# A change to a kernel

A Trainium2 kernel in raw Bass. Each change is traced through the code before it is run; then its result is given, and at the end why.

## The inputs

From the reference program:

~~~python
D_MODEL = 2048
BATCH = 1
SEQ = 256
DEPTH = 1
MIX_WIDTH = D_MODEL
DIFF_WIDTH = MIX_WIDTH // 2
MLA_WIDTH = MIX_WIDTH - DIFF_WIDTH
DH_DIFF = 64
DV_DIFF = 2 * DH_DIFF
H_DIFF = DIFF_WIDTH // DV_DIFF
QK_NOPE = 128
QK_ROPE = 64
QK_HEAD = QK_NOPE + QK_ROPE
V_MLA = 128
H_MLA = MLA_WIDTH // V_MLA
Q_LORA = 512
KV_LORA = 256
ROPE_THETA = 10000.0
D_FF = ((8 * D_MODEL + 3 * 256 - 1) // (3 * 256)) * 256
REL_BUCKETS = 32
REL_MAX_DIST = 128
Q_BLOCK = 128
EPS = 1e-6
Q_DIFF_COLS = H_DIFF * 2 * DH_DIFF
K_DIFF_COLS = H_DIFF * 2 * DH_DIFF
V_DIFF_COLS = H_DIFF * DV_DIFF
IN_COLS = Q_DIFF_COLS + K_DIFF_COLS + V_DIFF_COLS + Q_LORA + KV_LORA + QK_ROPE
N_MEM = 256
BRANCH_W = 1024
N_BRANCH = 3
CHUNK = 128
SG_GROUPS = 8
SG_GROUP_W = BRANCH_W // SG_GROUPS
SSM_GROUP_W = 16
SSM_GROUPS = BRANCH_W // SSM_GROUP_W
SSM_STATE = 64
XA_HEADS = 4
XA_HEAD_DIM = BRANCH_W // XA_HEADS
N_IN = 7 * BRANCH_W + N_BRANCH * D_MODEL
DT_MIN = 1e-3
DT_MAX = 1e-1
EIG_CLIP = 1e-4
def setup_inputs(seed=0):
    out = dict(first_inputs(seed))
    for name, value in second_inputs(seed + 1).items():
        if name != "x":
            out[name + "_2"] = value
    return out
def setup_inputs(seed=0):
    import zlib
    import numpy as np
    out = dict(_drawn_inputs(seed))
    spreads = {}
    factors = {'g_norm1': 8.0,
     'g_q_diff': 8.0,
     'g_k_diff': 8.0,
     'lambda_vecs': 8.0,
     'g_subln': 23.774,
     'g_q_a': 8.0,
     'g_kv_a': 8.0,
     'g_q_mla': 8.0,
     'g_k_mla': 8.0,
     'g_norm2': 7.068,
     'mem_norm_g_2': 41.711,
     'sg_ln_g_2': 42.456,
     'sg_ln_b_2': 64.0,
     'ssm_a_re_2': 64.0,
     'ssm_a_im_2': 26.352,
     'ssm_log_dt_2': 27.616,
     'ssm_b_re_2': 35.032,
     'ssm_b_im_2': 37.008,
     'ssm_c_re_2': 36.416,
     'ssm_c_im_2': 37.72,
     'glu_w_2': 27.0,
     'glu_b_2': 64.0,
     'pre_norm_g_2': 4.963,
     'post_norm_g_2': 8.0,
     'sg_w_2': 2.723,
     'sg_b_2': 8.0,
     'ssm_d_2': 8.0}
    for name, (base, spread) in spreads.items():
        noise = np.random.default_rng([zlib.crc32(name.encode()), seed]).standard_normal(out[name].shape)
        drawn = base * np.exp(spread * noise) if base else spread * noise
        out[name] = __import__('jax').numpy.asarray(drawn.astype(out[name].dtype))
    for name, factor in factors.items():
        out[name] = (out[name] * factor).astype(out[name].dtype)
    return out
~~~

## The kernel

This version passes the check below. Parts that the changes do not touch are left out, as marked.

~~~python
from contextlib import ExitStack, contextmanager
import numpy as np
import concourse.bass as bass
from concourse import mybir
F32 = mybir.dt.float32
F32R = mybir.dt.float32r
ALU = mybir.AluOpType
ACT = mybir.ActivationFunctionType
AXX = mybir.AxisListType.X
P = 128
SEQ = 256
TT = SEQ // P
# ... lines 13 to 46 left out
C_Q = ("gaga", "gaga", "gg")
# ... lines 48 to 76 left out
        self.engine, self.name, self.sem = engine, name, link
        self.n = dict.fromkeys(self.SERIES, 0)
        self.i, self.per = None, {}
    def at(self, series, ahead=0):
        v = self.n[series] + ahead
        return v if self.i is None or not self.per.get(series) else self.i * self.per[series] + v
# ... lines 83 to 100 left out
        before = dict(self.n)
# ... lines 102 to 110 left out
def build(nc, t, out):
    ctx = ExitStack()
    with ctx:
# ... lines 114 to 245 left out
        psum = ctx.enter_context(nc.psum_tensor("psum", [P, 8, W], F32))
# ... lines 247 to 252 left out
        raw_used, hi_ready, units_multiplied = sem("raw_used"), sem("hi_ready"), sem("units_multiplied")
# ... lines 254 to 260 left out
        act_link, dve_link, pool_link = sem("act_link"), sem("dve_link"), sem("pool_link")
# ... lines 262 to 264 left out
        mem_scaled, x_scaled, comb_set = sem("mem_scaled"), sem("x_scaled"), sem("comb_set")
# ... lines 266 to 272 left out
        head_out, head_scaled, head_oT, head_high, head_done = (sem("head_" + n) for n in ("out", "scaled", "oT", "high", "done"))
# ... lines 274 to 296 left out
        def _(sp):
# ... lines 298 to 352 left out
            for b in range(3):
                load(C_Q[b], walk("w_q_b", 0, b * W, W))
# ... lines 355 to 357 left out
            for b in range(4):
                if b == 1:
                    sp.wait_ge(head_done, 2 + 16)
# ... lines 361 to 399 left out
        def _(pe):
# ... lines 401 to 409 left out
            pe.sem_inc(head_done, 2)
# ... lines 411 to 580 left out
                        last = pe.transpose(psum[:, bank, j * P:(j + 1) * P], staged[:, s, j, :], ident[:, :])
                    last.then_inc(head_turned, 1)
            def score_first():
                for s, bank in enumerate((0, 5)):
                    pe.wait_ge(head_taken, s + 1)
                    if s == 0:
                        pe.wait_ge(pair_taken[0], (pl.n["block"] + 1) // 2 + 1)
                    for c in range(2):
                        half = slice(64 * c, 64 * c + 64)
                        for a in range(TT):
                            last = pe.matmul(psum[:, bank + c, a * SEQ:(a + 1) * SEQ], stT[half, s, 0, a * P:(a + 1) * P],
                                             stT[half, s, 0, SEQ:2 * SEQ], start=True, stop=True)
                    last.then_inc(head_scored, 1)
            multiply(G8[:3])
            turn_first()
            multiply(G8[:2])
            score_first()
            multiply(G8[:3])
            def turn_weights(s, wgt, done, h):
                pe.wait_ge(done, h)
                for kt in range(2):
                    for i in range(TT):
                        last = pe.transpose(psum[:, 4 * s, kt * SEQ + i * P:kt * SEQ + (i + 1) * P],
                                            wgt[:, i * SEQ + kt * P:i * SEQ + (kt + 1) * P], ident[:, :])
                last.then_inc(head_wT, 1)
            def weigh(s, wT, value, h, bank):
                pe.wait_ge(head_wT_taken, h)
                pe.wait_ge(head_done, h)
                for i in range(TT):
                    for kt in range(2):
                        last = pe.matmul(psum[:, bank, i * P:(i + 1) * P], wT[:, kt * SEQ + i * P:kt * SEQ + (i + 1) * P],
                                         value(kt), start=(kt == 0), stop=(kt == 1))
                last.then_inc(head_out, 1)
            def turn_out(s, scaled, h, bank):
                pe.wait_ge(head_scaled, h)
                for i in range(TT):
                    last = pe.transpose(psum[:, bank, 256 + i * P:256 + (i + 1) * P], scaled[:, i, :], ident[:, :])
                last.then_inc(head_oT, 1)
            def turn_diff(ahead):
                for s in range(2):
                    pe.wait_ge(head_staged, pl.at("head", ahead + s + 1))
                    for j in range(4):
                        last = pe.transpose(psum[:, 4 * s, j * P:(j + 1) * P], staged[:, s, j, :], ident[:, :])
                    last.then_inc(head_turned, 1)
            def score_diff(ahead):
                for s in range(2):
                    pe.wait_ge(head_taken, pl.at("head", ahead + s + 1))
                    pe.wait_ge(head_max, pl.at("head", ahead + s - 1))
                    for c in range(2):
                        half = slice(64 * c, 64 * c + 64)
                        for a in range(TT):
                            last = pe.matmul(psum[:, 4 * s + 1 + c, a * SEQ:(a + 1) * SEQ], stT[half, s, 0, a * P:(a + 1) * P],
                                             stT[half, s, 0, SEQ:2 * SEQ], start=True, stop=True)
                    last.then_inc(head_scored, 1)
            def weigh_diff(i):
                for s in range(2):
                    turn_weights(s, lg[:, s, 0, :], head_mixed, pl.at("head", s + 1))
                for s in range(2):
                    weigh(s, stT[:, s, 1, :], lambda kt: proj[:, kt, i * 256 + 2048 + s * P:i * 256 + 2048 + (s + 1) * P],
                          pl.at("head", s + 1), 4 * s + 3)
            def turn_out_diff():
                for s in range(2):
                    turn_out(s, staged[:, s, 4:6, :], pl.at("head", s + 1), 4 * s + 3)
            def first_latent():
                begin(c_hi, c_lo, 0, 2)
                multiply(C_Q[0])
            multiply(A8)
            pe.wait_ge(pair_taken[0], (pl.n["block"] + 1) // 2 + 1)
            pe.wait_ge(chunks_taken, pl.at("chunk", 2))
            pe.wait_ge(head_max, 2)
            turn_diff(2)
            pe.wait_ge(pair_taken[1], pl.n["block"] // 2 + 1)
            score_diff(2)
            for i in range(HD // 2):
                weigh_diff(i)
                if i < HD // 2 - 2:
                    turn_diff(4)
                elif i == HD // 2 - 1:
                    first_latent()
                turn_out_diff()
                if i < HD // 2 - 2:
                    score_diff(4)
                pl.step("head", 2)
            pe.wait_ge(head_done, pl.at("head", 0))
            for b in range(1, 3):
                begin(c_hi, c_lo, 0, 2)
                multiply(C_Q[b])
            for b in range(4):
                begin(c_hi, c_lo, 4, 1)
                multiply("g")
            banks_free()
            def turn_mla(ahead):
                for s in range(2):
                    pe.wait_ge(head_staged, pl.at("head", ahead + s + 1))
                    for j in range(4):
                        last = pe.transpose(psum[:, 4 * s, j * P:(j + 1) * P], staged[:, s, j, :], ident[:, :])
                    if s:
                        for j in range(4):
                            last = pe.transpose(psum[:, 3, j * P:(j + 1) * P], staged[:, j // 2, 4 + j % 2, :], ident[:, :])
                    last.then_inc(head_turned, 1)
            def score_mla(ahead):
                for s in range(2):
                    pe.wait_ge(head_taken, pl.at("head", ahead + s + 1))
                    if ahead:
                        pe.wait_ge(head_exp, pl.at("head", ahead + s - 1))
                for a in range(TT):
                    to = [psum[:, 4 * s + 2, a * SEQ:(a + 1) * SEQ] for s in range(2)]
                    for s in range(2):
                        part = slice(64 * s, 64 * s + 64)
                        pe.matmul(to[s], turned[part, 0, a * P:(a + 1) * P], turned[part, 0, SEQ:2 * SEQ], start=True, stop=False)
                    for s in range(2):
                        last = pe.matmul(to[s], stT[:, s, 0, a * P:(a + 1) * P], stT[:, s, 0, SEQ:2 * SEQ], start=False, stop=True)
                        if a:
                            last.then_inc(head_scored, 1)
            def weigh_mla(i):
                for s in range(2):
                    turn_weights(s, lg[:, s, 0, :], head_exp, pl.at("head", s + 1))
                for s in range(2):
                    weigh(s, stT[:, s, 1, :], lambda kt: kvm[:, kt, i * 512 + s * 256 + P:i * 512 + (s + 1) * 256],
                          pl.at("head", s + 1), 4 * s + 1)
            def turn_out_mla():
                for s in range(2):
                    turn_out(s, scaled_mla[:, s, :, :], pl.at("head", s + 1), 4 * s + 1)
            def first_out():
                pe.wait_ge(head_exp, pl.at("head", 2))
                multiply(A12)
                begin(x_hi, x_lo, 0, 8)
                multiply("gg")
            turn_mla(0)
            score_mla(0)
            turn_mla(2)
            score_mla(2)
            multiply(A4)
            sum_ada()
            for i in range(HD // 2):
                weigh_mla(i)
                if i < HD // 2 - 2:
                    turn_mla(4)
                elif i == HD // 2 - 1:
                    first_out()
                turn_out_mla()
                if i < HD // 2 - 2:
                    score_mla(4)
                pl.step("head", 2)
            multiply("ggggg")
            pe.wait_ge(head_done, pl.at("head", 0))
            multiply("g")
            for b in range(1, 4):
                begin(x_hi, x_lo, 0, 8)
                multiply(D_SEGS[b])
                if b % 2:
                    sum_ada()
            def turn_hidden(n):
                pe.wait_ge(hidden_set, n)
                turn_all(hid, 4)
            def ffn_body(seg, n=None, last=False):
                begin(x_hi, x_lo, 0, 8)
                multiply(seg)
                multiply(seg)
                if n is not None:
                    turn_hidden(n)
                if last:
                    sum_ada()
                begin(x_hi, x_lo, 0, 8)
                multiply(S0 + S0)
            turn_and_multiply(xn, "ga", lambda u: pe.wait_ge(xn_set, 2 if u < 2 else 4))
            begin(x_hi, x_lo, 0, 8)
# ... lines 748 to 1013 left out
        def _(act):
# ... lines 1015 to 1023 left out
            def split(seg, width=W):
                for kind in seg:
                    if kind == "g":
                        s, r = pl.slot("unit", SLOTS), pl.slot("raw", SLOTS)
                        act.wait_ge(landed[r], pl.landed())
                        act.wait_ge(units_multiplied, pl.at("unit", 1))
                        act.activation(w_hi[:, s, :, 0:width], raw[:, r, :, 0:width], ACT.Copy).then_inc(hi_ready, 1)
                        pl.step("unit")
                    pl.step("raw")
# ... lines 1033 to 1052 left out
            def high_and_split(hi, kinds, scale=None, shift=None):
                for k in range(0, KD, 2):
                    high(hi[:, k:k + 2, :], scale and [scale(k), scale(k + 1)], shift and [shift(k), shift(k + 1)], 4 + k // 2 % 4)
                    split(kinds)
# ... lines 1057 to 1123 left out
            for k in range(0, KD, 2):
                high(x_hi[:, k:k + 2, :], [comb[:, 0, k + j:k + j + 1] for j in range(2)], [mod_cols[:, 0, k + j:k + j + 1] for j in range(2)],
                     4 + k // 2 % 4)
                split("g" if k < 12 else "gg" if k == 12 else "")
# ... lines 1128 to 1140 left out
                    last.then_inc(norm_asked, 1)
                    act.wait_ge(norm_asked, pl.at("norm", 1))
                    pl.step("norm")
            def square_heads(a):
                act.activation(squares[:, a, :], proj[:, a, 0:D], ACT.Square).then_inc(qk_squared, 1)
            def high_latent(k):
                high(c_hi[:, k:k + 2, :], [col("g_q_a", k + j) if k < 4 else col("g_kv_a", k - 4 + j) for j in range(2)])
            def take_weights(s, dst, h):
                act.wait_ge(head_wT, h)
                act.activation(dst, psum[:, 4 * s, :], ACT.Copy).then_inc(head_wT_taken, 1)
            def begin_diff(ahead):
                for s in range(2):
                    act.wait_ge(head_turned, pl.at("head", ahead + s + 1))
                    bank = 4 * s if ahead or s else 7
                    act.activation(stT[:, s, 0, 0:SEQ], psum[:, bank, 0:SEQ], ACT.Identity, scale=col("g_q_diff"))
                    act.activation(stT[:, s, 0, SEQ:2 * SEQ], psum[:, bank, SEQ:2 * SEQ], ACT.Identity,
                                   scale=col("g_k_diff")).then_inc(head_taken, 1)
            def weights_diff(ahead):
                for s in range(2):
                    act.wait_ge(head_max, pl.at("head", ahead + s + 1))
                    for c in range(2):
                        for a in range(TT):
                            e = lg[:, s, c, a * SEQ:(a + 1) * SEQ]
                            k = 2 * c + a
                            last = act.activation(e, e, ACT.Exp, bias=small[:, s, k:k + 1], accum_out=small[:, s, 4 + k:5 + k])
                    last.then_inc(head_exp, 1)
            act.wait_ge(line_out, 16)
            for n in range(1, 8):
                width = in_width(IN_ORDER[n])
                split(S0, width)
                copy_out(cols_of(IN_ORDER[n - 1]), 4, in_width(IN_ORDER[n - 1]))
                if n == 2:
                    evicted()
                    act.wait_ge(ssm_cols_set, 1)
                    square_latent()
                if n == 4:
                    high_latent(0)
                    high_latent(2)
                if n == 6:
                    evicted()
                    square_heads(0)
                    split("gg", width)
                    square_heads(1)
                    split("gg", width)
                    continue
                if n == 7:
                    split("gg", width)
                    begin_diff(0)
                    split("gg", width)
                    weights_diff(0)
                    continue
                split(S0, width)
                if n == 4:
                    high_latent(4)
            copy_out(cols_of(IN_ORDER[7]), 0)
            pl.step("norm", 4)
            all_multiplied()
            def square_out():
                for s in range(2):
                    take_weights(s, stT[:, s, 1, :], pl.at("head", s + 1))
                for s in range(2):
                    act.wait_ge(head_out, pl.at("head", s + 1))
                    for a in range(TT):
                        last = act.activation(staged[:, s, 4 + a, :], psum[:, 4 * s + 3, a * P:(a + 1) * P], ACT.Square,
                                              scale=P ** -0.5, accum_out=stats[:, 5 + s, a:a + 1])
                    last.then_inc(norm_asked, 1)
            def high_diff(i):
                for s in range(2):
                    act.wait_ge(head_oT, pl.at("head", s + 1))
                    pl.link(act.activation(turned[:, s, 0:SEQ], psum[:, 4 * s + 3, 256:512], ACT.Identity, scale=comb[:, 2, 0:1]))
                    act.activation(x_hi[:, i * 2 + s:i * 2 + s + 1, :], turned[:, s, 0:SEQ].unsqueeze(1), ACT.Copy).then_inc(head_high, 1)
            split(A8)
            begin_diff(2)
            for i in range(HD // 2 - 1):
                square_out()
                weights_diff(2)
                high_diff(i)
                if i < HD // 2 - 2:
                    begin_diff(4)
                pl.step("head", 2)
# ... lines 1221 to 1226 stand in the diff
            act.wait_ge(head_done, pl.at("head", 2))
            def square_q(half):
                evicted()
                for a in range(TT):
                    cut = slice(half * 768, (half + 1) * 768)
                    act.activation(squares[:, a, cut], qm[:, a, cut], ACT.Square).then_inc(latent_squared, 1)
                pl.step("norm")
            def square_k(half):
                evicted()
                for a in range(TT):
                    k = kvm[:, a, half * 1024:(half + 1) * 1024].rearrange("p (h n) -> p h n", n=256)[:, :, 0:P]
# ... lines 1238 to 1244 stand in the diff
            copy_out(proj[:, :, 2 * W:3 * W], 1)
            square_q(1)
            for b in range(1, 4):
                split("g")
                copy_out(proj[:, :, (b + 2) * W:(b + 3) * W], 1)
                if b == 2:
                    square_k(0)
            copy_out(proj[:, :, 6 * W:7 * W], 0)
            square_k(1)
            def begin_mla(ahead):
                for s in range(2):
                    act.wait_ge(head_turned, pl.at("head", ahead + s + 1))
                    act.activation(stT[:, s, 0, 0:SEQ], psum[:, 4 * s, 0:SEQ], ACT.Identity, scale=col("g_q_mla"))
                    last = act.activation(stT[:, s, 0, SEQ:2 * SEQ], psum[:, 4 * s, SEQ:2 * SEQ], ACT.Identity, scale=col("g_k_mla"))
                    if s:
                        last = act.activation(turned[:, 0, :], psum[:, 3, :], ACT.Copy)
                    last.then_inc(head_taken, 1)
            def weights_mla(ahead):
                for s in range(2):
                    act.wait_ge(head_max, pl.at("head", ahead + s + 1))
                    for a in range(TT):
                        last = act.activation(lg[:, s, 0, a * SEQ:(a + 1) * SEQ], psum[:, 4 * s + 2, a * SEQ:(a + 1) * SEQ], ACT.Exp,
                                              bias=small[:, s, a:a + 1], scale=SC_MLA, accum_out=small[:, s, 4 + a:5 + a])
                    last.then_inc(head_exp, 1)
            def take_weights_mla():
                for s in range(2):
                    take_weights(s, stT[:, s, 1, :], pl.at("head", s + 1))
            def high_mla(i):
                for s in range(2):
                    act.wait_ge(head_oT, pl.at("head", s + 1))
                    act.activation(x_hi[:, i * 2 + 8 + s:i * 2 + 9 + s, :], psum[:, 4 * s + 1, 256:512].unsqueeze(1),
                                   ACT.Copy).then_inc(head_high, 1)
            begin_mla(0)
            begin_mla(2)
            weights_mla(0)
            for i in range(HD // 2 - 1):
                take_weights_mla()
                weights_mla(2)
                high_mla(i)
                if i < HD // 2 - 2:
                    begin_mla(4)
                pl.step("head", 2)
            split(A4 + A12 + S0)
            take_weights_mla()
            high_mla(HD // 2 - 1)
            pl.step("head", 2)
            def square_block(b, done, to):
                act.wait_ge(x1_block, done)
                for a in range(TT):
                    last = act.activation(to[a], x1[:, a, b * W:(b + 1) * W], ACT.Square, accum_out=part_sums[:, a, b:b + 1])
                pl.link(last)
                act.sem_inc(x1_squared, 1)
            spare = [x1_spare[:, a, :] for a in range(TT)]
            for b in range(4):
                seg = D_SEGS[b]
                split("g" * (seg[:8].count("g") - (4 if b == 0 else 0)))
                if b:
                    square_block(b - 1, b, spare)
                split("g" * seg[8:].count("g"))
            pl.step("block", 4)
            square_block(3, 4, spare)
            pl.step("norm")
            all_multiplied()
            high_and_split(x_hi, "ga", lambda k: comb[:, 1, k:k + 1], lambda k: mod_cols[:, 2, k:k + 1])
            def high_hidden(at):
                for k in range(2):
                    high(f_hi[:, bass.ds(at + 2 * k, 2), :])
            def ffn_body(seg, at=None):
                split(seg + seg + S0)
                if at is not None:
                    high_hidden(at)
                    act.wait_ge(chunks_turned, pl.at("chunk", 0))
                tanh_out(hid[:, :, :], 4)
                split(S0)
            split(S0)
            tanh_out(hid[:, :, :], 4)
            split(S0)
            pl.step("block", 2)
            for b in range(3):
                ffn_body(S1, b * 4)
# ... lines 1325 to 1328 left out
            split(S0 + "gg")
            high_hidden(20)
            split("g" * 42)
# ... lines 1332 to 1339 left out
            def up_to(u):
                split("g" * (first + u + LEAD - pl.n["unit"]))
# ... lines 1342 to 1546 left out
            for b in range(4):
                split("g" * max(0, first + min(F_END + 8 * b + 8 + LEAD, OUT_END) - pl.n["unit"]))
# ... lines 1549 to 1563 left out
        def _(dve):
            pl = Place(dve, "dve", dve_link)
            link = pl.link
            def work(seg, width=W):
                for kind in seg:
                    r = pl.slot("raw", SLOTS)
                    if kind == "g":
                        s = pl.slot("unit", SLOTS)
                        dve.wait_ge(hi_ready, pl.at("unit", 1))
                        dve.tensor_tensor(w_lo[:, s, :, 0:width], raw[:, r, :, 0:width], w_hi[:, s, :, 0:width].bitcast(F32),
                                          ALU.subtract).then_inc(raw_used, 1)
                        pl.step("unit")
                    else:
                        g, k = pl.n["fold"] // KD, pl.n["fold"] % KD
                        to, c = sums_of(g), c_act[:, 2, k:k + 1]
                        if kind == "b":
                            s = pl.slot("ring", RING)
                            src = ring[:, s, :]
                            dve.wait_ge(ring_landed[s], 16 * (pl.n["ring"] // RING + 1))
                            dve.wait_ge(ring_used, pl.at("ring", RING))
                            before = g - 1 if g < BY_RING or g == 9 else g
                        else:
                            src = raw[:, r, :, :].rearrange("p a n -> p (a n)")
                            dve.wait_ge(landed[r], pl.landed())
                            dve.wait_ge(raw_used, pl.at("raw", SLOTS))
                            before = g
                        if k:
                            last = dve.scalar_tensor_tensor(to, src, c, to, ALU.mult, ALU.add)
                        else:
                            if before > 0:
                                dve.wait_ge(ada_summed, before)
                            last = dve.tensor_scalar(to, src, c, None, ALU.mult)
                        pl.step("fold")
                        if kind == "b":
                            last.then_inc(ring_used, 1)
                            pl.step("ring")
                            continue
                        last.then_inc(raw_used, 1)
                    pl.step("raw")
# ... lines 1603 to 1755 left out
                    work(seg[8:12])
                    plain([(mem_kT[:, 2:4, :].rearrange("p k t -> p (k t)"), 0, W)])
                    work(seg[12:])
                    plain([(mem_kT[:, 4:6, :].rearrange("p k t -> p (k t)"), 0, W)])
                    continue
                if n == 7:
                    sum_heads(0)
                    work("gg")
                    sum_heads(1)
                    take_ada(6)
                    work("gg")
                    stage_diff(0, 0)
                    stage_diff(0, 1)
                    work("gg")
                    dve.wait_ge(bias_in, 16 * TT)
                    scores_diff(0, 0, (0,))
                    work("g")
                    scores_diff(0, 0, (1,))
                    work("g")
                    continue
                if n == 2:
                    work(seg[:4], width)
                    plain([(mem_kT[:, 6:8, :].rearrange("p k t -> p (k t)"), 0, W)])
                    work(seg[4:], width)
                    continue
                work(seg[:8], width)
                if n == 3:
                    scale_latent()
                if n == 4:
                    low_all(c_hi[:, 0:4, :], c_lo[:, 0:4, :], 4, True)
                if n in (3, 5):
                    take_ada(4 + (n - 3) // 2)
                work(seg[8:], width)
                if n == 4:
                    low_all(c_hi[:, 4:6, :], c_lo[:, 4:6, :], 2, True)
            pl.step("block", 8)
            def take_out(s, h, from_turned, dst, src):
                dve.wait_ge(head_high, h)
                dve.tensor_tensor(dst, src.unsqueeze(1), from_turned, ALU.subtract).then_inc(head_done, 1)
            def mix_diff(ahead):
                for s in range(2):
                    dve.wait_ge(head_exp, pl.at("head", ahead + s + 1))
                    link(dve.reciprocal(small[:, s, 8:12], small[:, s, 4:8]))
                    link(dve.tensor_scalar(small[:, s, 10:12], small[:, s, 10:12], lam[:, 5:6], None, ALU.mult))
                    for a in range(TT):
                        e = lg[:, s, 0, a * SEQ:(a + 1) * SEQ]
                        last = dve.tensor_scalar(e, e, small[:, s, 8 + a:9 + a], None, ALU.mult)
                    link(last)
                    for a in range(TT):
                        e = lg[:, s, 0, a * SEQ:(a + 1) * SEQ]
                        last = dve.scalar_tensor_tensor(e, lg[:, s, 1, a * SEQ:(a + 1) * SEQ], small[:, s, 10 + a:11 + a], e,
                                                        ALU.mult, ALU.add)
                    last.then_inc(head_mixed, 1)
            def scale_diff():
                for s in range(2):
                    dve.wait_ge(norm_given, pl.at("norm", s + 1))
                    for a in range(TT):
                        last = dve.tensor_scalar(staged[:, s, 4 + a, :], psum[:, 4 * s + 3, a * P:(a + 1) * P],
                                                 stats[:, 5 + s, a:a + 1], None, ALU.mult)
                    last.then_inc(head_scaled, 1)
            def end_diff(i):
                for s in range(2):
                    h = slice(i * 2 + s, i * 2 + s + 1)
                    take_out(s, pl.at("head", s + 1), x_hi[:, h, :].bitcast(F32), x_lo[:, h, :], turned[:, s, 0:SEQ])
                pl.step("norm", 2)
            pl.step("norm", HD // 2)
            for s in range(2):
                stage_diff(0, s, 1)
            work("aa")
            mix_diff(0)
            for i in range(HD // 2 - 1):
                if i < HD // 2 - 2:
                    for s in range(2):
                        stage_diff(i, s, 2)
                work("a")
                scores_diff(i, 2)
                scale_diff()
                work("a")
                mix_diff(2)
                end_diff(i)
# ... lines 1836 to 1841 stand in the diff
                lo, hi = (slice(0, 32),), (slice(32, 64),)
                at = (slice(None),) * (len(x.shape) - 1)
                x1, x2, d1, d2 = x[at + lo], x[at + hi], dst[at + lo], dst[at + hi]
                dve.tensor_tensor(d1, x1, cos, ALU.mult)
                dve.tensor_tensor(d2, x2, cos, ALU.mult)
                link(dve.tensor_tensor(tmp, x2, sin, ALU.mult))
                link(dve.tensor_tensor(d1, d1, tmp, ALU.subtract))
                link(dve.tensor_tensor(tmp, x1, sin, ALU.mult))
                link(dve.tensor_tensor(d2, d2, tmp, ALU.add))
            q4 = qm.rearrange("p a (h n) -> p a h n", n=192)[:, :, :, P:192]
            gain_q = pe_gain[:, 0:1, :].unsqueeze(1).to_broadcast([P, TT, HD // 2, 64])
            wide = [rope[:, n, :, :].unsqueeze(2).to_broadcast([P, TT, HD // 2, 32]) for n in range(2)]
            def stats_of(first, half):
                return head_stats[:, first:first + 16].rearrange("p (a h) -> p a h", a=TT)[:, :, 4 * half:4 * half + 4]
            def sum_q(half):
                dve.wait_ge(latent_squared, 2 * half + 2)
                for a in range(TT):
                    last = dve.tensor_reduce(stats_of(0, half)[:, a, :],
                                             squares[:, a, half * 768:(half + 1) * 768].rearrange("p (h n) -> p h n", n=192), AXX, ALU.add)
                last.then_inc(norm_asked, 1)
            def rotate_q(half):
                heads = slice(4 * half, 4 * half + 4)
                link(dve.tensor_tensor(q4[:, :, heads, :], q4[:, :, heads, :], gain_q, ALU.mult))
                rotate(q_pe[:, :, heads, :], q4[:, :, heads, :], rtmp[:, :, heads, :], wide[0], wide[1])
            def sum_k(half):
                dve.wait_ge(latent_squared, 4 + 2 * half + 2)
                for a in range(TT):
                    last = dve.tensor_reduce(stats_of(16, half)[:, a, :], lg[:, a, half, :].rearrange("p (h n) -> p h n", n=P), AXX, ALU.add)
                link(last)
                for a in range(TT):
# ... lines 1872 to 1878 stand in the diff
            rotate_q(0)
            work("g")
            link(dve.tensor_tensor(k_pe[:, :, :], kpe, kpe, ALU.mult))
            link(dve.tensor_reduce(head_stats[:, 32:34], k_pe[:, :, :], AXX, ALU.add))
            link(dve.tensor_tensor(kpe, kpe, pe_gain[:, 1:2, :].to_broadcast([P, TT, 64]), ALU.mult))
            work("g")
            rotate(k_pe[:, :, :], kpe, rtmp[:, :, 0, :], rope[:, 0, :, :], rope[:, 1, :, :])
            work("g")
            pl.step("block", 7)
            sum_k(0)
            def late_heads():
                sum_q(1)
                sum_k(1)
                rotate_q(1)
            dve.wait_ge(norm_given, pl.at("norm", 2))
            pl.step("norm", 2)
            q_by = head_stats[:, 0:16].rearrange("p (a h) -> p a h", a=TT)
            k_by = head_stats[:, 16:32].rearrange("p (a h) -> p a h", a=TT)
            def finish_scores(h, s, scale):
                dve.wait_ge(head_scored, h)
                link(dve.tensor_reduce(small[:, s, 0:2], psum[:, 4 * s + 2, :].rearrange("p (a k) -> p a k", a=TT), AXX, ALU.max,
                                       negate=True))
                dve.tensor_scalar(small[:, s, 0:2], small[:, s, 0:2], scale, None, ALU.mult).then_inc(head_max, 1)
            def stage_mla(i, ahead):
                for s in range(2):
                    h = i * 2 + ahead + s
                    if s == 0 and h:
                        dve.wait_ge(head_turned, HD + h)
                    hq, hk = q_by[:, :, h:h + 1], k_by[:, :, h:h + 1]
                    dve.tensor_tensor(staged[:, s, 0:2, :], qm[:, :, 192 * h:192 * h + P], hq.to_broadcast([P, TT, P]), ALU.mult)
                    dve.tensor_tensor(staged[:, s, 2:4, :], kvm[:, :, 256 * h:256 * h + P], hk.to_broadcast([P, TT, P]), ALU.mult)
                    part = slice(64 * s, 64 * s + 64)
                    dve.tensor_tensor(staged[:, 0, 4:6, part], q_pe[:, :, h:h + 1, :].rearrange("p a h n -> p a (h n)"),
                                      hq.to_broadcast([P, TT, 64]), ALU.mult)
                    dve.tensor_tensor(staged[:, 1, 4:6, part], k_pe[:, :, :], hk.to_broadcast([P, TT, 64]),
                                      ALU.mult).then_inc(head_staged, 1)
            def max_mla(ahead):
                for s in range(2):
                    work("aa")
                    finish_scores(pl.at("head", ahead + s + 1), s, SC_MLA)
            def sums_mla(ahead):
                for s in range(2):
                    dve.wait_ge(head_exp, pl.at("head", ahead + s + 1))
                    k = 8 + (pl.n["head"] + ahead) // 2 % 2 * 2
                    link(dve.reciprocal(small[:, s, k:k + 2], small[:, s, 4:6]))
            def scale_mla():
                k = 8 + pl.n["head"] // 2 % 2 * 2
                for s in range(2):
                    dve.wait_ge(head_out, pl.at("head", s + 1))
                    for a in range(TT):
                        last = dve.tensor_scalar(scaled_mla[:, s, a, :], psum[:, 4 * s + 1, a * P:(a + 1) * P], small[:, s, k + a:k + a + 1],
                                                 None, ALU.mult)
                    last.then_inc(head_scaled, 1)
            def end_mla(i):
                for s in range(2):
                    h = slice(i * 2 + 8 + s, i * 2 + 9 + s)
                    take_out(s, pl.at("head", s + 1), x_hi[:, h, :].bitcast(F32), x_lo[:, h, :], psum[:, 4 * s + 1, 256:512])
            stage_mla(0, 0)
            stage_mla(0, 2)
            max_mla(0)
            late_heads()
            sums_mla(0)
            for i in range(HD // 2 - 1):
                if i == 0:
                    dve.wait_ge(norm_given, pl.at("norm", 2))
                    pl.step("norm", 2)
                if i < HD // 2 - 2:
                    stage_mla(i, 4)
                if i == 0:
                    take_ada(BY_RING)
                max_mla(2)
                scale_mla()
                sums_mla(2)
                end_mla(i)
                pl.step("head", 2)
            work("gg")
            scale_mla()
            work("gg")
            end_mla(HD // 2 - 1)
            pl.step("head", 2)
# ... lines 1959 to 2473 left out
        def _(pool):
# ... lines 2475 to 2545 left out
            pool.wait_ge(head_done, 2 + 16)
# ... lines 2547 to 2662 left out
~~~

## The check

Each version is built for the chip and then run in the instruction-level simulator with its race detector on. The run must end, and the outputs must be finite and agree with the reference within bounds. A version can fail by a data race, a semaphore race, a deadlock, NaN or inf, wrong values, a read of memory that it has not written, or a refusal by the build. The simulator fills memory that was never written with NaN and refuses most reads of bytes that still belong to an earlier tile.

## Change 1, to the kernel above

~~~diff
--- before.py
+++ after.py
@@ -1221,6 +1221,7 @@
                 pl.step("norm", 2)
             split(C_Q[0])
             square_out()
+            split(C_Q[1])
             high_diff(HD // 2 - 1)
             pl.step("head", 2)
             pl.step("norm", 2)
@@ -1238,7 +1239,8 @@
                     act.activation(lg[:, a, half, :].rearrange("p (h n) -> p h n", n=P), k, ACT.Square).then_inc(latent_squared, 1)
                 pl.step("norm")
             for b in range(1, 3):
-                split(C_Q[b])
+                if b == 2:
+                    split(C_Q[b])
                 copy_out(proj[:, :, (b - 1) * W:b * W], 2)
             square_q(0)
             split("g")
@@ -1836,6 +1838,7 @@
                 pl.step("head", 2)
             work(C_Q[0])
             scale_diff()
+            work(C_Q[1])
             end_diff(HD // 2 - 1)
             pl.step("head", 2)
             def rotate(dst, x, tmp, cos, sin):
@@ -1872,7 +1875,7 @@
                     k = stats_of(16, half)[:, a, :]
                     last = dve.tensor_scalar(k, k, head_stats[:, 32 + a:33 + a], None, ALU.add)
                 last.then_inc(norm_asked, 1)
-            work(C_Q[1] + C_Q[2])
+            work(C_Q[2])
             dve.wait_ge(pe_in, 32)
             sum_q(0)
             work("g")
~~~

### Trace

1. Hunks in order.
 - ACT: `split(C_Q[1])` ("gaga", two units) now sits between `square_out()` and the last `high_diff`. It touches raw, w_hi, landed, units_multiplied and hi_ready.
 - ACT: the later loop splits only for b == 2. Its `copy_out` calls stay.
 - DVE: `work(C_Q[1])` is placed between `scale_diff()` and the last `end_diff`. It touches w_lo, the fold sums and raw_used.
 - DVE: the later call becomes `work(C_Q[2])`.
 - PE, SP and Pool are unchanged.

2. Do the consumers keep one order? ACT has C_Q[0], C_Q[1], C_Q[2]; DVE has the same, and so do SP's `load(C_Q[b], ...)` and PE's `multiply(C_Q[b])`. The unit, raw and fold counters therefore give the same slots as before.

3. Does ACT stall on slots? `split` waits for `units_multiplied`. In the MLA tail, ACT runs `split(A4 + A12 + S0)` before `take_weights_mla()`, while PE multiplies those units only after `weigh_mla`. The `- (4 if b == 0 else 0)` puts four units there, so at least four slots exist. At C_Q[1], PE can finish C_Q[0] in `first_latent()`, which comes before `turn_out_diff()`. The two new units fit.

4. Does a raw load stall? With at least four slots, the second "g" of C_Q[1] (raw r+2) reuses at latest raw r-2. That is a C_Q[0] entry, which DVE consumes before `scale_diff`. The load body is left out, but the printed SP loop has no wait between the C_Q blocks. No cycle appears.

5. Is there a cycle through the heads? DVE `work(C_Q[1])` waits for hi_ready from ACT, which has already sent norm_asked in `square_out`. PE `turn_out_diff` needs only head_scaled from `scale_diff`. ACT `high_diff` then needs head_oT, and DVE `end_diff` needs head_high. Everything advances.

6. Fold groups: the a's are A8 (8), C_Q[0] (2), C_Q[1] (2) and A4 (4), 16 in all before `sum_ada()`. C_Q[1] holds folds 10 and 11 of the group if A8 opens it, so `ada_summed` is not waited for there.

7. Which waits did the old position supply? ACT used to execute `act.wait_ge(head_done, pl.at("head", 2))` with head = 8, so a value of 10, before splitting C_Q[1]. `pe.sem_inc(head_done, 2)` supplies 2, so 10 means all eight differential heads are finished. PE's matmuls on C_Q[1] inherited that order through hi_ready and DVE's raw_used. Does PE have its own wait of equal strength? It has `pe.wait_ge(head_done, pl.at("head", 0))`, a value of 8, which means only six heads are finished. Heads 7 and 8 are not covered.

8. Which banks does C_Q[1] use? `multiply` is left out, so its banks come from its printed guards. Block 11 (odd) runs while `score_first` puts head 0 in banks 0 and 1, after waiting for `pair_taken[0]`; its other uses are 5 and 6. `score_diff(2)`, with banks 1 and 2, needs `pair_taken[1]`. Even blocks thus have banks 0 and 1, odd blocks 2 and 3. After `block` = 12, C_Q[0] is block 12 (banks 0, 1), which fits beside outputs living in 3 and 7. C_Q[1] is block 13, banks 2 and 3. The MLA tail agrees: block 19 runs in 2 and 3 while outputs sit in 1 and 5.

9. Who still uses bank 3? For s = 0, `turn_out` writes `psum[:, 3, 256:512]`, and ACT `high_diff(3)` reads it through `psum[:, 4 * s + 3, 256:512]`. In the new order ACT sends hi_ready for C_Q[1] before that read, and DVE raises raw_used for C_Q[1] before `end_diff`. PE finishes the transposes for head 8, passes head_done >= 8 (reached by `end_diff(2)`), and may start block 13 into bank 3.

10. Could another wait close it? Pair 1's last block was 11, whose copy PE already waited for before `score_diff(2)`, so a pair_taken wait does not cover the new read. Nothing printed orders ACT's read before PE's write. The Trainium skill's PSUM page says TensorE writing and ScalarE reading one bank and quadrant together is a collision, and that a guard by bank is needed.

11. The remaining accesses: DVE's `end_diff` reads x_hi and turned, not PSUM, and `copy_out` for block 12 still follows head_done >= 10. Both are sound.

12. Weighing: no deadlock is found. The lost order on bank 3 between `high_diff` for head 7 and the C_Q[1] matmuls is the fault. The inferred bank map is its one uncertain part. A race report is expected before any wrong value is compared.

Verdict before the run: it fails with a data race (chance of passing: 10 in 100).

### Result

The version failed with a data race.

~~~text
PsumBankConflict: PSUM bank conflict (core 0): Activation READ(psum) and the earlier PE WRITE(psum) both use PSUM bank 3, partitions 0-31, and nothing orders them: the earlier instruction is PE instruction #1221 and engine Activation is only synchronized with PE instructions through #1207.
Prior Instruction I-3599 :  PE Matmult out=[dt.float32@psum_set+1536:[[4096, 128], [1, 512]]] in=[dt.float32r@w_lo_set+2560:[[4096, 128], [1, 512]], dt.float32r@c_hi_set+384:[[1536, 128], [1, 128]]] start_tensor_calc=False stop_tensor_calc=False tile_size=(128, 128) tile_position=(0, 0)  update:S[units_multiplied]++1
Current Instruction I-12152 : ACT Activation wait:S[head_oT]>=7 out=[dt.float32@turned_set:[[1024, 128], [1, 256]]] in=[dt.float32@psum_set+1792:[[4096, 128], [1, 256]], 0, dt.float32@comb_set+32:[[48, 128], [1, 1]], 0] func=ActivationFunctionType.Identity  update:S[act_link]++1
~~~

## Trying a fix

Steps 7 to 9 found this: ACT's read at `psum_set+1792` (bank 3, column 256, `head_oT` >= 7) is `high_diff` for head 7, and PE #1221 fills bank 3 from +1536, while ACT knows PE only through #1207. PE must itself wait for `head_done` >= 10.

~~~diff
--- before.py
+++ after.py
@@ -662,5 +662,5 @@
                     score_diff(4)
                 pl.step("head", 2)
-            pe.wait_ge(head_done, pl.at("head", 0))
+            pe.wait_ge(head_done, pl.at("head", 2))
             for b in range(1, 3):
                 begin(c_hi, c_lo, 0, 2)
~~~

With `head` at 8 the wait becomes 10: the initial 2 plus all eight differential heads. DVE raises each count after `head_high`, so ACT's reads of banks 3 and 7 precede the C_Q[1] matmuls. The main risk is a cycle, but the last `high_diff` and `end_diff` need only C_Q[1] loads, free slots and PE's transposes, all issued or released before this wait. Left-out slot and load code leaves a small doubt. Chance of passing: 91 in 100.

The patched version passed the check.

The run confirms that PE's wait for 10 removes the conflict and brings no deadlock or second fault; it was not run on a chip. The patch cures the fault and keeps all moved lines. PE gives up starting C_Q[1] beside the last `high_diff` and `end_diff`. The wait also takes in DVE's last subtractions, which bank 3 does not need, but the kernel before the change had that order too. The forecast's free slots rest partly on left-out code.

## Why change 1 failed

The deciding rule is that PE's writes and ACT's reads of one PSUM bank and quadrant must be ordered; it is in the message and on the Trainium skill's PSUM page. Before the change, ACT split C_Q[1] only after its own `act.wait_ge(head_done, pl.at("head", 2))`, and hi_ready, then DVE's raw_used, carried that order to PE; DVE's work on C_Q[1] also came only after its last `end_diff`.

On a chip. That page reports error 1004 and mostly wrong read data for such a collision. The matmul can also overwrite the transposed head before it is read. Harm depends on timing; not run on a chip.

The trace in hindsight. The forecast was right, and by the true cause. Step 7 decided it, and steps 8 to 10 placed the write and the read in bank 3 and found no other order.

Step 8 inferred the bank map, because `multiply` is left out; the offset in the message confirms bank 3. Steps 3 and 4 inferred at least four slots, and step 4 also left the load body unread. The patched version keeps the moved work and passes, which supports their finding of no deadlock. No second fault was named, and none showed.

To carry over. When operand preparation for a matmul moves ahead of a wait on another engine, check whether that wait was also what kept the matmul out of a PSUM bank still being read. Then count in heads what the matmul engine's own wait covers.
